# A change to a kernel

A Trainium2 kernel in raw Bass. Each change is traced through the code before it is run; then its result is given, and at the end why.

## The inputs

From the reference program:

~~~python
D_MODEL = 1024
BATCH = 1
SEQ = 256
DEPTH = 2
DEC_BATCH = 1
DEC_SEQ = 64
PAST_LEN = 128
CHUNK = 64
Q_BLOCK = 128
EPS = 1e-6
ROPE_THETA = 10000.0
H_A = 4
DK_A = 48
DV_A = 96
GATE_RANK = 16
GATE_TAU = 16.0
W_B = 256
CONV_W = 3
H_C = 4
D_C = 48
DV_C = 2 * D_C
MIX_WIDTH = H_A * DV_A + W_B + H_C * DV_C
IN_SIZES = (H_A * DK_A, H_A * DK_A, H_A * DV_A, GATE_RANK, H_A * DV_A,
            W_B, W_B, W_B, H_C * 2 * D_C, H_C * 2 * D_C, H_C * DV_C)
N_IN = sum(IN_SIZES)
D_FF = 2816
N_EXPERTS = 8
TOP_K = 2
D_FF_E = 3584
N_DENSE = (DEPTH + 1) // 2
N_MOE = DEPTH // 2
kernel_name = 'hymba_gla_conv_diffattn_streaming_step'
F32 = jnp.float32
_drawn_inputs = setup_inputs
def setup_inputs(seed: int = 0) -> dict:
    key = jax.random.key(seed)
    it = iter(list(jax.random.split(key, 32)))
    def nrm(shape, scale):
        return jax.random.normal(next(it), shape, F32) * scale
    def gain(shape):
        return 1.0 + 0.02 * jax.random.normal(next(it), shape, F32)
    return {
        'x_prompt': nrm((BATCH, SEQ, D_MODEL), 1.0),
        'x_sample': nrm((DEC_BATCH, DEC_SEQ, D_MODEL), 1.0),
        'state_gla': nrm((DEPTH, DEC_BATCH, H_A, DK_A, DV_A), 0.5),
        'state_conv': nrm((DEPTH, DEC_BATCH, CONV_W - 1, W_B), 1.0),
        'cache_k': nrm((DEPTH, DEC_BATCH, PAST_LEN, H_C, 2, D_C), 1.0),
        'cache_v': nrm((DEPTH, DEC_BATCH, PAST_LEN, H_C, DV_C), 1.0),
        'g_mix': gain((DEPTH, D_MODEL)),
        'w_in': nrm((DEPTH, D_MODEL, N_IN), D_MODEL ** -0.5),
        'w_g2': nrm((DEPTH, GATE_RANK, H_A * DK_A), GATE_RANK ** -0.5),
        'b_g2': nrm((DEPTH, H_A * DK_A), 0.1),
        'g_gla': gain((DEPTH, DV_A)),
        'w_conv': nrm((DEPTH, CONV_W, W_B), CONV_W ** -0.5),
        'g_q': gain((DEPTH, D_C)),
        'g_k': gain((DEPTH, D_C)),
        'lambda_q1': nrm((DEPTH, D_C), 0.1),
        'lambda_k1': nrm((DEPTH, D_C), 0.1),
        'lambda_q2': nrm((DEPTH, D_C), 0.1),
        'lambda_k2': nrm((DEPTH, D_C), 0.1),
        'g_sub': gain((DEPTH, DV_C)),
        'w_out': nrm((DEPTH, MIX_WIDTH, D_MODEL), MIX_WIDTH ** -0.5),
        'g_ffn': gain((DEPTH, D_MODEL)),
        'ffn_w_gate': nrm((N_DENSE, D_MODEL, D_FF), D_MODEL ** -0.5),
        'ffn_w_up': nrm((N_DENSE, D_MODEL, D_FF), D_MODEL ** -0.5),
        'ffn_w_down': nrm((N_DENSE, D_FF, D_MODEL), D_FF ** -0.5),
        'w_router': nrm((N_MOE, D_MODEL, N_EXPERTS), D_MODEL ** -0.5),
        'moe_w_gate': nrm((N_MOE, N_EXPERTS, D_MODEL, D_FF_E), D_MODEL ** -0.5),
        'moe_w_up': nrm((N_MOE, N_EXPERTS, D_MODEL, D_FF_E), D_MODEL ** -0.5),
        'moe_w_down': nrm((N_MOE, N_EXPERTS, D_FF_E, D_MODEL), D_FF_E ** -0.5),
    }
def setup_inputs(seed=0):
    import zlib
    import numpy as np
    out = dict(_drawn_inputs(seed))
    spreads = {}
    factors = {'g_gla': 8.863, 'g_sub': 4.133, 'g_ffn': 3.105}
    for name, (base, spread) in spreads.items():
        noise = np.random.default_rng([zlib.crc32(name.encode()), seed]).standard_normal(out[name].shape)
        drawn = base * np.exp(spread * noise) if base else spread * noise
        out[name] = jnp.asarray(drawn.astype(out[name].dtype))
    for name, factor in factors.items():
        out[name] = (out[name] * factor).astype(out[name].dtype)
    return out
~~~

## The kernel

This version passes the check below. Parts that the changes do not touch are left out, as marked.

~~~python
from contextlib import ExitStack
from itertools import zip_longest
import numpy as np
import concourse.bass as bass
from concourse import mybir
F32 = mybir.dt.float32
FR = mybir.dt.float32r
BF = mybir.dt.bfloat16
I32 = mybir.dt.int32
U32 = mybir.dt.uint32
ALU = mybir.AluOpType
ACT = mybir.ActivationFunctionType
AX_X = mybir.AxisListType.X
# ... lines 14 to 17 left out
T = SEQ + DEC
TILES = [(0, 128), (128, 128), (256, 64)]
NT = len(TILES)
CH = 64
CHUNKS = [(0, 0), (0, 64), (1, 0), (1, 64), (2, 0)]
H = 4
# ... lines 24 to 55 left out
def _unit(u, cuts):
    UNITS.append(u)
    for j, c in enumerate(cuts):
        CUTS.append((len(UNITS) - 1, j) + c)
for _l in range(DEPTH):
    for _n, _c in (("kc", KC), ("qc", QC)):
        _unit(("in", _l, _c, 256), [(_n, _l, 0), (_n, _l, 1)])
        _unit(("in", _l, _c + 256, 128), [(_n, _l, 2)])
    for _n, _c in (("qa", QA), ("ka", KA)):
        _unit(("in", _l, _c, 192), [(_n, _l, 0), (_n, _l, 1)])
    for _n, _c in (("vc", VC), ("va", VA)):
        _unit(("in", _l, _c, 256), [(_n, _l, 0), (_n, _l, 1)])
        _unit(("in", _l, _c + 256, 128), [(_n, _l, 2)])
    for _n, _c in (("bb", BB), ("cb", CB), ("hb", HB)):
        _unit(("in", _l, _c, 256), [(_n, _l, 0), (_n, _l, 1)])
    _unit(("in", _l, RA, 256), [("ra", _l, 0), ("ra", _l, 1)])
    _unit(("in", _l, RA + 256, 128), [("ra", _l, 2)])
    for _c in range(2):
        for _j in range(2):
            _unit(("wo", _l, _c, _j), [("wo", _l, _c, 2 * _j), ("wo", _l, _c, 2 * _j + 1)])
    if _l == 0:
# ... lines 77 to 102 left out
assert 2 * NP % PR == 0 and 2 * NP % SR == 0 and PR * PIECE >= RING * SLOT
STRAIGHT = NE // 2 - 1
PSLOT = [6] + [(len(UNITS) + j) % RING for j in range(RING)] + [3, 4, 5]
AWAY = 100000.0
WIDE = FC // 2
GROUPS = [(8 * _g, 4, (2 * _g, 2 * _g + 1)) for _g in range(WIDE)] + [(8 * WIDE, 2, (FC - 1,))]
HT_AT = [_a + 2 * _n + 5 + _i for _a, _n, _ms in GROUPS[:-1] for _i in range(2)] + [4 * FC + 7]
SILU_AT = {_a + _n - 1 + SR: (_a + _n, _ms) for _a, _n, _ms in GROUPS}
GATED_AT = {_a + 2 * _n - 1 + SR: (_a + 2 * _n, _ms) for _a, _n, _ms in GROUPS}
def gate_up(q):
    a, n, ms = GROUPS[min(q // 8, WIDE)]
    up, s = divmod(q - a, n)
    return up, s, ms
X_AT = NP - 3
HEADS = NT * H
FILL = [("vc", 2), ("va", 0), ("va", 1), ("va", 2), ("bb", 0), ("bb", 1), ("cb", 0), ("cb", 1), ("hb", 0), ("hb", 1), ("ra", 0), ("ra", 1)]
Q_FILL = 12
JOBS = {r: [] for r in "CTSOD"}
JOBS["T"] += [("par",)]
for _k in range(KB):
    JOBS[XT_RING[_k]].append(("xt", _k))
JOBS["T"] += [("bcast", 0), ("bcast", 1)]
for _l in range(DEPTH):
    JOBS["C"] += [c[2:] for c in CUTS[KC0[_l]:KC0[_l] + N_IN]]
    JOBS["C"] += [("yc", _l, t) for t in range(NT)]
# ... lines 128 to 143 stand in the diff
    JOBS["D"] += [("U", _l, 0), ("U", _l, 1), ("oa", _l, 2), ("oa", _l, 0), ("oa", _l, 1), ("U", _l, 2)]
    for _o in range(KB):
        JOBS[WO_RING[_o]].append(("wo", _l, _o))
    if _l == 0:
        JOBS["D"] += [("ss", 1), ("R", 1)]
        for _f in range(FB):
            JOBS["C"].append(("g", _f))
            JOBS["T"].append(("u", _f))
        for _o in range(KB):
            JOBS[DN_RING[_o]].append(("dT", _o))
JOBS["S"] += [("xk", t, 0) for t in range(NT)]
JOBS["C"] += [("xk", t, 1) for t in range(NT)]
JOBS["D"] += [("lg",), ("lgr",), ("own",)]
JOBS["T"] += [("rk",), ("cnt",)]
class PsumRing:
    def __init__(self, banks, jobs, full, free):
        self.banks, self.full, self.free = banks, full, free
        self.n = {j: i for i, j in enumerate(jobs)}
        assert len(self.n) == len(jobs)
        self.count = len(jobs)
    def bank(self, job):
        return self.banks[self.n[job] % len(self.banks)]
    def begin(self, pe, job):
        n = self.n[job]
        if n >= len(self.banks):
            pe.wait_ge(self.free, n - len(self.banks) + 1)
        return self.bank(job)
    def filled(self, job):
        return self.n[job] + 1
    emptied = filled
class Steps:
    def __init__(self, eng, sem):
        self.eng, self.sem, self.n = eng, sem, 0
    def __call__(self, ins):
        self.wait(self.mark(ins))
    def mark(self, ins):
        ins.then_inc(self.sem, 1)
        self.n += 1
        return self.n
    def wait(self, n):
        self.eng.wait_ge(self.sem, n)
def build(nc, A, O):
    (y_p, y_s, k_p, v_p, gla_p, conv_p, k_s, v_s, gla_s, conv_s) = O
    hx = nc.dram_tensor("token_rows", (T, D), F32, kind="Internal").ap()
    table = nc.dram_tensor("slot_table", (P * MAXB * NE, 4), F32, kind="Internal").ap()
    with ExitStack() as ctx:
        def sb(name, shape, dt=F32, stack=ctx):
            return stack.enter_context(nc.sbuf_tensor(name, shape, dt))
        def sem(name):
            return ctx.enter_context(nc.semaphore(name))
        banks = [ctx.enter_context(nc.psum_tensor(f"bank{i}", [P, 512], F32)) for i in range(4)]
# ... lines 195 to 201 stand in the diff
        RO = PsumRing(banks[6:7], JOBS["O"], sem("O_full"), sem("O_free"))
        RD = PsumRing(banks[7:8], JOBS["D"], sem("D_full"), sem("D_free"))
        RING_OF = {"C": RC, "T": RT, "S": RS, "O": RO, "D": RD}
        layers = ExitStack()
        xT_lo = sb("xT_lo", [P, KB, T], FR, layers)
        Rb = sb("Rb", [P, T], F32, layers)
        layers.close()
        x = sb("x", [P, NT, D])
        before = ExitStack()
        ring = sb("ring", [P, RING, SLOT], F32, before)
        cut_hi = sb("cut_hi", [P, CR, CUT], FR, before)
        cut_lo = sb("cut_lo", [P, CR, CUT], FR, before)
        CG = sb("CG", [P, DEPTH, 2, NT, DK], F32, before)
        SG = sb("SG", [P, DEPTH, 2, NT, DK], F32, before)
        mixed_ = ExitStack()
        fT = sb("fT", [P, 2, T], F32, mixed_)
        mixed_.close()
        sg = sb("sg", [P, 2, T], F32, before)
        before.close()
        raw = sb("raw", [P, PR * PIECE])
        const = sb("const_sb", [P, CONST_W])
        pcol = sb("pcol", [P, 60])
        bc = sb("bc", [P, 576])
        wga = sb("wga", [P, DEPTH, KB, GR])
# ... lines 226 to 236 left out
        def C(name, rows=P):
# ... lines 238 to 242 left out
        def gcol(norm):
            at = (norm % 2) * 16 + (norm // 2) * 8
            return pcol[:, at:at + 8]
        def wconv(l, j, b):
            at = 32 + l * 6 + j * 2 + b
            return pcol[:, at:at + 1]
# ... lines 249 to 252 left out
        def ycol(w, l, k):
            at = 48 + 6 * w + 3 * l + k
            return pcol[:, at:at + 1]
# ... lines 256 to 267 left out
        S = sb("S", [P, len(CHUNKS) + 1, 2, DV], F32, front)
# ... lines 269 to 305 left out
        nm = mb("nm", [P, 2, 2])
# ... lines 307 to 401 left out
        nm_ready, ratio_ready, am_ready = sem("nm_ready"), sem("ratio_ready"), sem("am_ready")
# ... lines 403 to 413 left out
        heads_order = [("oc", 0), ("oa", 2), ("oa", 0), ("oa", 1), ("oc", 1), ("oc", 2)]
        def rs_slot(l, what, t):
            if what in ("oa", "oc"):
# ... lines 417 to 461 left out
        def _(sp):
# ... lines 463 to 503 left out
            def pair(e, first, begin=False):
                for i in range(2 * NP):
# ... lines 506 to 516 left out
                    else:
                        sp.wait_ge(lo_ready, first + (i + 1))
# ... lines 519 to 542 left out
        def _(pool):
# ... lines 544 to 549 left out
            def rsqrt_scores(slot, rows, t):
                v, r, e = small_ss[0:rows, slot, 0:H], small_rs[0:rows, slot, 0:H], sm0e[0:rows]
                pool.wait_ge(RS.free, RS.emptied(("s", l, H * t + H - 1)))
                step(nc.gpsimd.tensor_tensor(e, sm0[0:rows, t], sm0[0:rows, t], ALU.mult))
                step(nc.gpsimd.tensor_scalar(e, e, EPS * DV, None, ALU.mult))
                pool.wait_ge(ss_ready, ss_count(l, "oc", t))
# ... lines 556 to 623 left out
            def history_out(l):
                pool.wait_ge(RT.free, RT.emptied(("hist", l)))
# ... lines 626 to 632 left out
            for l in range(DEPTH):
# ... lines 634 to 645 left out
                for what, t in heads_order:
                    if (what, t) == ("oc", 1):
# ... lines 648 to 655 left out
                    else:
                        rsqrt_scores(slot, rows, t)
                        if t < 2:
                            pool.wait_ge(RO.free, RO.emptied(("oc", l, t)))
# ... lines 660 to 672 left out
            for t, (t0, rows) in enumerate(TILES):
                pool.wait_ge(RC.free, RC.emptied(("xk", t, 1)))
                pool.wait_ge(RS.free, RS.emptied(("xk", t, 0)))
# ... lines 676 to 690 left out
            def turn(n, first):
                pool.wait_ge(t_full, n * 9 + 2)
                if not first:
# ... lines 694 to 698 left out
                if first:
# ... lines 700 to 720 left out
        def _(act):
# ... lines 722 to 728 left out
            at = 0
            for name in ("g_q", "g_k", "lambda_q1", "lambda_k1", "lambda_q2", "lambda_k2"):
                n = DEPTH * A[name].shape[1]
                act.dma_start(brow[0:1, at:at + n], A[name].rearrange("l d -> (l d)").unsqueeze(0)).then_inc(brow_in, 16)
                at += n
# ... lines 734 to 791 left out
            for l in range(DEPTH):
# ... lines 793 to 809 left out
                def copy_t(job, out, in_):
                    act.wait_ge(RT.full, RT.filled(job))
                    nc.scalar.copy(out, in_).then_inc(RT.free, 1)
                def heads_copy(name, t, out):
                    t0, rows = TILES[t]
                    copy_t((name, l, t), out[:, :, t0:t0 + rows], RT.bank((name, l, t)).rearrange("p (h n) -> p h n", h=H)[:, :, 0:rows])
                def squares_oa(t):
                    rows = TILES[t][1]
                    b = RD.bank(("oa", l, t))[0:rows, 0:H * DV]
                    act.wait_ge(RD.full, RD.filled(("oa", l, t)))
                    if t == 2:
                        act.wait_ge(k_out, 16 * 3 * (l + 1))
                    squares(b, rows)
                    nc.scalar.copy(Ya[0:rows, t], b).then_inc(RD.free, 1)
                def squares_oc(t):
                    rows = TILES[t][1]
                    act.wait_ge(RO.full, RO.filled(("oc", l, t)))
                    squares(RO.bank(("oc", l, t))[0:rows, 0:384], rows)
                    nc.scalar.copy(Yc[0:rows, t], RO.bank(("oc", l, t))[0:rows, 0:384]).then_inc(RO.free, 1)
                def swish(b):
                    act.wait_ge(RC.free, RC.emptied(("ra", l, b)))
                    nc.scalar.activation(sraT[:, b], sraT[:, b], ACT.Silu).then_inc(sra_ready, 1)
                def probs(n):
                    t, h = divmod(n, H)
                    rows, keys = TILES[t][1], [128, 256, 192][t]
# ... lines 835 to 841 stand in the diff
                    last.then_inc(RS.free, 1)
                def probs_T(m):
                    t = m // H
                    rows = TILES[t][1]
                    act.wait_ge(RT.full, RT.filled(("at", l, m)))
                    b = RT.bank(("at", l, m)).rearrange("p (k n) -> p k n", k=4)
                    if t < 2:
                        nc.scalar.copy(aT[:, m % 2, 0:t + 1, :], b[:, 0:t + 1, :]).then_inc(RT.free, 1)
                    else:
                        nc.scalar.copy(aT[:, m % 2, 0, 0:rows], b[:, 0, 0:rows])
                        nc.scalar.copy(aT[0:DEC, m % 2, 1, 0:rows], b[0:DEC, 1, 0:rows]).then_inc(RT.free, 1)
                def decay_exp(out, in_, scale):
                    nc.scalar.activation(out, in_, ACT.Exp, scale=scale).then_inc(exps_ready, 1)
                if l == 0:
                    lambdas()
                else:
                    hi(q0 + 3)
                hi(q0 + 4)
                act.wait_ge(rstd_ready, 4 * l + 2)
                rows_copy("kc", 0, krow)
                hi(q0 + 5)
                rows_copy("kc", 1, krow)
                if l == 0:
                    act.wait_ge(RT.full, RT.filled(("par2",)))
                    nc.scalar.copy(pcol[:, 48:60], RT.bank(("par2",))[:, 0:12]).then_inc(RT.free, 1)
# ... lines 867 to 870 left out
                rows_copy("qc", 0, qrow)
                hi(q0 + 8)
                rows_copy("qc", 1, qrow)
                hi(q0 + 9)
                rows_copy("qc", 2, qrow)
                squares_of("qc", qrow)
                hi(q0 + 10)
                copy_t(("pk", l), pkT[:], RT.bank(("pk", l)).rearrange("p (h n) -> p h n", h=H))
                hi(q0 + 11)
                heads_copy("kt", 0, kT)
                hi(q0 + 12)
                act.wait_ge(RD.free, RD.emptied(("gl", l, 1)))
                step(nc.scalar.activation(e1, z, ACT.Abs))
                step(nc.scalar.activation(e1, e1, ACT.Exp, scale=-1.0))
                nc.scalar.activation(e1, e1, ACT.Ln, bias=1.0).then_inc(ln_ready, 1)
                heads_copy("kt", 1, kT)
                hi(q0 + 13)
                heads_copy("kt", 2, kT)
                heads_copy("qt", 0, qT)
                hi(q0 + 14)
                if l:
                    act.wait_ge(v_out, 16 * 2)
                rows_copy("vc", 0, vc)
                for n in range(HEADS):
                    if n in (9, 10):
# ... lines 896 to 905 stand in the diff
                        decay_exp(ed, ed, 1.0 / 16)
                    if n in (0, 1):
                        rows_copy("vc", n + 1, vc)
                        heads_copy("qt", n + 1, qT)
                    if n in (2, 3, 4):
                        t = n - 2
                        rows = TILES[t][1]
                        copy_t(("kd", l, t), kdn[0:rows, t], RT.bank(("kd", l, t)).rearrange("p (r n) -> p r n", r=2)[0:rows, :, 0:P])
                        rows_copy("va", t, va)
                    if n:
                        hi(q0 + Q_FILL + n + 2)
                    if n == 1:
                        act.wait_ge(d_ready, 2 * l + 2)
                        decay_exp(eq, d1, 1.0 / 16)
                        decay_exp(ek, d1, -1.0 / 16)
                        act.wait_ge(RT.free, RT.emptied(("tok", "vc", l, 2)))
                        act.dma_start(v_p[l, 0].rearrange("(t p) h d -> p t (h d)", p=P), vc[:, 0:2]).then_inc(v_out, 16)
                        act.dma_start(v_s[l, 0].rearrange("t h d -> t (h d)"), vc[0:DEC, 2]).then_inc(v_out, 16)
                    if n == 2:
                        decay_exp(eb, cum, 1.0 / 16)
                w0 = WO0[l]
                def y_high(k):
                    act.wait_ge(ya_gated, NT * l + k + 1)
                    nc.scalar.copy(y_hi[:, k, :], sraT[:, k]).then_inc(yhi_ready, 1)
                swish(0)
                act.wait_ge(RT.full, RT.filled(("hist", l)))
                nc.scalar.copy(hrow, RT.bank(("hist", l))[0:8, 0:P]).then_inc(RT.free, 1)
                probs_T(HEADS - 2)
# ... lines 934 to 937 left out
                probs_T(HEADS - 1)
                hi(w0 + 2)
                swish(2)
                squares_oc(2)
# ... lines 942 to 1022 left out
            act.wait_ge(RS.free, RS.emptied(("wo", 1, WO_RING.rindex("S"))))
            act.wait_ge(k_out, 16 * 3 * DEPTH)
            x_copy(RS, 0, 0)
            x_copy(RS, 1, 0)
# ... lines 1027 to 1029 left out
            x_copy(RS, 2, 0)
# ... lines 1031 to 1039 left out
            def xg_hi(base, first, ks=range(KB)):
                for k in ks:
                    if k % 4 == 0:
                        act.wait_ge(t_full, base + k // 4 + 1)
                    b = tb[(first + k // 4) % 2]
# ... lines 1045 to 1061 left out
            def experts(count, ip, done):
                for i in range(done, count * NP):
# ... lines 1064 to 1105 left out
        def _(dve):
# ... lines 1107 to 1159 left out
            def sum_squares(l, what, t, rows, groups):
                n = ss_count(l, what, t)
                dve.wait_ge(sq_ready, n)
                V.tensor_reduce(small_ss[0:rows, rs_slot(l, what, t), 0:groups],
                                sq[0:rows, (n - 1) % 2, :].rearrange("p (g d) -> p g d", g=groups), AX_X, ALU.add).then_inc(ss_ready, 1)
# ... lines 1165 to 1177 left out
            def lambdas():
# ... lines 1179 to 1182 left out
                V.tensor_reduce(lamt[:], lp, AX_X, ALU.add).then_inc(lam_exp, 1)
# ... lines 1184 to 1188 left out
            for l in range(DEPTH):
# ... lines 1190 to 1268 left out
                for t, (t0, rows) in enumerate(TILES):
                    sum_squares(l, "kc", t, rows, 8)
# ... lines 1271 to 1281 left out
                for t, (t0, rows) in enumerate(TILES):
                    sum_squares(l, "qc", t, rows, 8)
# ... lines 1284 to 1323 left out
                                                 RD.bank(job)[0:rows, H * CH * (t % 2):H * CH * (t % 2) + H * CH])
                    last.then_inc(RD.free, 1)
                ebc = eb.rearrange("p r (c n) -> p r c n", n=CH)
                def state(i):
                    job = ("U", l, i)
                    dve.wait_ge(RD.full, RD.filled(job))
                    for c in ((0, 1), (2, 3), (4,))[i]:
                        U = RD.bank(job)[:, 2 * DV * (c % 2):2 * DV * (c % 2) + 2 * DV].rearrange("p (r d) -> p r d", r=2)
                        if c == 0:
                            if l:
                                dve.wait_ge(st_out, 16 * 4)
                            step(V.tensor_copy(S[:, 0], U))
                            continue
                        prev = 5 if c == 4 else c - 1
                        if c == 4:
                            dve.wait_ge(s0_in, 32 * (l + 1))
                        step(V.scalar_tensor_tensor(out=S[:, c, 0], in0=S[:, prev, 0], scalar=ebc[:, 0, c, CH - 1:CH], in1=U[:, 0],
                                                    op0=ALU.mult, op1=ALU.add))
                        last = V.scalar_tensor_tensor(out=S[:, c, 1], in0=S[:, prev, 1], scalar=ebc[:, 1, c, CH - 1:CH], in1=U[:, 1],
                                                      op0=ALU.mult, op1=ALU.add)
                        if c == 2:
                            step(last)
                    last.then_inc(RD.free, 1)
                    dve.wait_ge(RD.free, RD.emptied(job))
                def most(n):
# ... lines 1349 to 1355 stand in the diff
                    rows, keys = TILES[t][1], [128, 256, 192][t]
                    dve.wait_ge(RS.free, RS.emptied(("s", l, m)))
                    step(V.reciprocal(rc1[0:rows], sm1[0:rows, m % 2:m % 2 + 1]))
                    step(V.tensor_scalar(ratio[0:rows], rc1[0:rows], neglam[0:rows, l:l + 1], sm0[0:rows, t, h:h + 1], ALU.mult, ALU.mult))
                    if m >= 2:
                        dve.wait_ge(RT.full, RT.filled(("at", l, m - 2)))
                    V.scalar_tensor_tensor(out=am[0:rows, m % 2, 0:keys], in0=pe_[0:rows, m % 2, 1, 0:keys], scalar=ratio[0:rows],
                                           in1=pe_[0:rows, m % 2, 0, 0:keys], op0=ALU.mult, op1=ALU.add).then_inc(am_ready, 1)
                    dve.wait_ge(am_ready, HEADS * l + m + 1)
                for n in range(HEADS):
                    job = (FILL[n][0], l, FILL[n][1])
                    if n in (6, 7):
                        state(n - 6)
                    most(n)
                    if n:
                        differ(n - 1)
                    if n == 1:
                        decayed_keys()
                    if n in (4, 5):
                        causal(n - 4)
                    if n:
                        lo(q0 + Q_FILL + n + 1)
                    if n == 0:
                        decays()
# ... lines 1380 to 1388 stand in the diff
                    if n == 10:
                        sum_squares(l, "oa", 1, TILES[1][1], H)
                    if n in (9, 10):
# ... lines 1392 to 1398 stand in the diff
                        by_R(job, bbs[:, job[2]], Rb[:])
                    elif job[0] == "cb":
                        by_R(job, cbs[:, job[2]], R2[:])
                    elif job[0] == "hb":
                        history(job[2])
# ... lines 1404 to 1409 stand in the diff
                    dve.wait_ge(R.full, R.filled(job))
                    V.scalar_tensor_tensor(out=sraT[:, k], in0=R.bank(job)[:, 0:T], scalar=ycol(0, l, k), in1=sraT[:, k],
                                           op0=ALU.mult, op1=ALU.mult).then_inc(R.free, 1)
                    dve.wait_ge(R.free, R.emptied(job))
                    dve.nop().then_inc(ya_gated, 1)
                def y_low(i, k0, k1, src):
                    dve.wait_ge(yhi_ready, 7 * l + i + 1)
                    V.tensor_tensor(y_lo[:, k0:k1, :], src, y_hi[:, k0:k1, :].bitcast(F32), ALU.subtract).then_inc(ylo_ready, 1)
                def yc_low(t):
                    t0, rows = TILES[t]
                    dve.wait_ge(yhi_ready, 7 * l + 5 + t)
                    for k in range(3):
                        last = V.scalar_tensor_tensor(out=y_lo[:, 5 + k, t0:t0 + rows], in0=RC.bank(("yc", l, t))[:, 128 * k:128 * k + rows],
                                                      scalar=ycol(1, l, k), in1=y_hi[:, 5 + k, t0:t0 + rows].bitcast(F32),
                                                      op0=ALU.mult, op1=ALU.subtract)
                    last.then_inc(RC.free, 1)
                differ(HEADS - 1)
                lo(q0 + N_IN + 1)
                y_gated(0, RS)
                y_gated(1, RS)
                by_R(("ra", l, 2), sraT[:, 2], Rb[:])
                y_low(0, 0, 1, sraT[:, 0:1])
                y_low(1, 1, 2, sraT[:, 1:2])
                gated_conv()
                dve.wait_ge(RT.free, RT.emptied(("at", l, HEADS - 1)))
                y_gated(2, RT)
                dve.wait_ge(RO.full, RO.filled(("oc", l, 2)))
                sum_squares(l, "oc", 2, TILES[2][1], H)
# ... lines 1438 to 1440 left out
                dve.wait_ge(rs_ready, rs_slot(l, "oc", 2) + 1)
                V.tensor_tensor(Yc[0:rows, 2].rearrange("p (g d) -> p g d", g=H), Yc[0:rows, 2].rearrange("p (g d) -> p g d", g=H),
                                small_rs[0:rows, rs_slot(l, "oc", 2), 0:H].unsqueeze(2).to_broadcast([rows, H, DV]), ALU.mult).then_inc(yc2_ready, 1)
# ... lines 1444 to 1516 left out
            def xg_lo(first, base, ks=range(KB)):
                for k in ks:
                    if k % 4 == 0:
                        dve.wait_ge(th_ready, base + (first + k // 4 + 1))
                    b = tb[(first + k // 4) % 2]
# ... lines 1522 to 1568 left out
            V.tensor_reduce(cntm[0:1, 0:1], RT.bank(("cnt",))[0:1, 0:NE], AX_X, ALU.max).then_inc(RT.free, 1)
# ... lines 1570 to 1585 left out
            step(V.tensor_reduce(at_rank[:], picked[:], AX_X, ALU.add))
# ... lines 1587 to 1619 left out
            def experts(count, ip, done):
                for i in range(done, count * NP):
# ... lines 1622 to 1662 left out
        def _(pe):
# ... lines 1664 to 1719 left out
            def warm_up(count):
                for _ in range(count):
# ... lines 1722 to 1734 left out
            for l in range(DEPTH):
# ... lines 1736 to 1771 left out
                features(RC, ("qc", l, 2))
                rows_T("qc", 1)
                features(RC, ("qa", l, 0))
                rows_T("qc", 2)
                features(RC, ("qa", l, 1))
                if l == 0:
                    pe.wait_ge(w_small, 16 * 5)
                gate_logits(0)
                pe.wait_ge(past_in, 32 * (l + 1))
                heads_T(("pk", l), 0, pkr)
                features(RC, ("ka", l, 0))
                gate_logits(1)
                pe.wait_ge(rope_ready, 6 * l + 1)
                heads_T(("kt", l, 0), 0, krope[:, 0])
                features(RC, ("ka", l, 1))
                pe.wait_ge(rope_ready, 6 * l + 2)
                heads_T(("kt", l, 1), 1, krope[:, 1])
                features(RC, ("vc", l, 0))
                pe.wait_ge(rope_ready, 6 * l + 3)
                heads_T(("kt", l, 2), 2, krope[:, 2])
                def first_queries():
                    pe.wait_ge(rope_ready, 6 * l + 4)
                    heads_T(("qt", l, 0), 0, qrope[:, 0])
                features(RC, ("vc", l, 1), None, first_queries)
                rows_T("vc", 0)
# ... lines 1797 to 1803 stand in the diff
                    if t < 2:
                        keys = P * (t + 1)
                        return mm(b[:, c, 0:keys], q, kT[ends, h, 0:keys], True, True)
                    mm(b[0:rows, c, 0:PAST], q, pkT[ends, h, :], True, True)
                    return mm(b[0:rows, c, PAST:PAST + DEC], q, kT[ends, h, SEQ:T], True, True)
                def decayed_T(t):
                    t0, rows = TILES[t]
                    b = RT.begin(pe, ("kd", l, t))
                    for r in range(2):
                        last = tr(b[0:rows, 256 * r:256 * r + 128], ed[:, r, t0:t0 + rows], P)
                    last.then_inc(RT.full, 1)
                def inner(i, across):
                    if across:
                        step.wait(step.n)
                        b = RD.bank(("att", l, i))
                    else:
                        b = RD.begin(pe, ("att", l, i))
                    for t in ((0, 1), (2,))[i]:
                        t0, rows = TILES[t]
                        for r in range(2):
                            for c in range(rows // CH):
                                a, p0 = t0 + CH * c, CH * c
                                q0 = HW - p0 if across else p0
                                o = H * CH * (t % 2) + CH * (2 * r + q0 // HW)
                                last = mm(b[p0:p0 + CH, o:o + CH], ek[q0:q0 + DK, r, a:a + CH], eq[q0:q0 + DK, r, a:a + CH], True, True)
# ... lines 1829 to 1847 left out
                def recurrent(t, across):
# ... lines 1849 to 1853 left out
                    for c in range(rows // CH):
# ... lines 1855 to 1859 left out
                        if before >= 0:
                            for h in range(H):
                                r, q0 = h // 2, HW * (h % 2)
                                if across == (q0 != p0):
                                    work.append((b[p0:p0 + CH, DV * h:DV * h + DV], qb[q0:q0 + DK, r, a:a + CH], S[q0:q0 + DK, before, r, :]))
                        turns.append([(m, not across and i == 0, i == len(work) - 1 and across == (before >= 0)) for i, m in enumerate(work)])
                    for pair in zip_longest(*turns):
                        for turn in pair:
                            if turn is not None:
                                (o, lhsT, rhs), start, stop = turn
                                last = mm(o, lhsT, rhs, start, stop)
                    if across:
                        last.then_inc(RD.full, 1)
                    else:
                        step.mark(last)
                def attended(m):
                    t, h = divmod(m, H)
                    rows = TILES[t][1]
                    pe.wait_ge(RT.free, RT.emptied(("at", l, m)))
                    b = RO.begin(pe, ("oc", l, t)) if h == 0 else RO.bank(("oc", l, t))
                    vs = [[(vc[:, 0], P)], [(vc[:, 0], P), (vc[:, 1], P)], [(pv, P), (vc[:, 2], DEC)]][t]
                    for i, (v, nk) in enumerate(vs):
                        last = mm(b[0:rows, DV * h:DV * h + DV], aT[0:nk, m % 2, i, 0:rows], v[0:nk, DV * h:DV * h + DV], i == 0, i == len(vs) - 1)
                    if h == H - 1:
                        last.then_inc(RO.full, 1)
                def differ_T(m):
                    t = m // H
                    rows = TILES[t][1]
                    pe.wait_ge(am_ready, HEADS * l + m + 1)
                    b = RT.begin(pe, ("at", l, m))
# ... lines 1890 to 1912 stand in the diff
                        heads_T(("qt", l, n + 1), n + 1, qrope[:, n + 1])
                    if n in (2, 3, 4):
                        pe.wait_ge(gk_ready, 2 * l + 1)
                        decayed_T(n - 2)
                        rows_T("va", n - 2)
                    if n in (3, 4):
                        pe.wait_ge(gk_ready, 2 * l + 2)
                        inner(n - 3, False)
                    if n in (5, 6, 10):
                        if n == 5:
                            pe.wait_ge(RT.free, RT.emptied(("tok", "va", l, 2)))
                        update(*{5: (0, 0), 6: (1, 2), 10: (2, 4)}[n])
                    if n in (7, 8, 9):
                        if n == 7:
                            pe.wait_ge(qb_ready, l + 1)
                            pe.wait_ge(s0_in, 32 * (l + 1))
                        recurrent((n - 5) % 3, False)
                def ya_T(R, k):
                    pe.wait_ge(y_normed, 5 * l + 4)
                    b = R.begin(pe, ("ya", l, k))
                    for t, (t0, rows) in enumerate(TILES):
                        last = tr(b[:, t0:t0 + rows], Ya[0:rows, t, P * k:P * k + P], rows)
                    last.then_inc(R.full, 1)
                def yc_T(t):
                    t0, rows = TILES[t]
                    if t < 2:
                        pe.wait_ge(y_normed, 5 * l + (1, 5)[t])
                    else:
                        pe.wait_ge(yc2_ready, l + 1)
                    b = RC.begin(pe, ("yc", l, t))
                    for k in range(3):
                        last = tr(b[:, P * k:P * k + rows], Yc[0:rows, t, P * k:P * k + P], rows)
                    last.then_inc(RC.full, 1)
                def history_T():
                    pe.wait_ge(hist_ready, l + 1)
                    tr(RT.begin(pe, ("hist", l))[0:8, 0:P], hcol, P).then_inc(RT.full, 1)
                history_T()
# ... lines 1950 to 1957 stand in the diff
                ya_T(RT, 2)
                yc_T(0)
                yc_T(1)
                attended(HEADS - 1)
                def y_ready(k):
                    if k < 5:
                        pe.wait_ge(ylo_ready, 4 * l + (1, 2, 4, 3, 3)[k])
                    else:
                        pe.wait_ge(RC.free, RC.emptied(("yc", l, 2)))
                def wo_cut(c, m, between=None):
                    rows_cut(WO0[l] + NWO * c + m, WO_RING, [("wo", l, o) for o in range(KB)], c, 2 * m, m == NWO - 1,
                             lambda k: y_hi[:, k, :], lambda k: y_lo[:, k, :], y_ready, between)
                wo_cut(0, 0)
                wo_cut(0, 1, lambda: yc_T(2))
                wo_cut(0, 2)
                wo_cut(0, 3)
                wo_cut(1, 0)
                wo_cut(1, 1)
                wo_cut(1, 2)
                if l:
                    def x_rows(R, t, half):
                        t0, rows = TILES[t]
                        Rx, job = norm_end(3, 4 * half + 3)
                        pe.wait_ge(Rx.free, Rx.emptied(job))
# ... lines 1982 to 1985 left out
                    x_rows(RS, 0, 0)
                    x_rows(RS, 1, 0)
# ... lines 1988 to 2008 left out
            def filler(count):
                for _ in range(count):
# ... lines 2011 to 2015 left out
            x_rows(RS, 2, 0)
# ... lines 2017 to 2022 left out
            pe.wait_ge(RO.free, RO.count)
# ... lines 2024 to 2040 left out
            def xg_T(first, base, halves=range(2)):
                for i in halves:
                    if base is None:
                        pe.wait_ge((x0_left, x0_right)[i], 1)
                    else:
                        pe.wait_ge(t_free, base + (first + i - 1))
                    for k in range(4):
                        last = tr(tb[(first + i) % 2][:, 128 * k:128 * k + 128], xg[:, 512 * i + 128 * k:512 * i + 128 * k + 128], P)
                    last.then_inc(t_full, 1)
            pe.wait_ge(G_ready, 1)
            pe.wait_ge(RS.free, RS.count)
            pe.wait_ge(RC.free, RC.count)
            pe.wait_ge(RT.free, RT.count)
# ... lines 2054 to 2060 left out
            def experts(count, ip, first=False):
                for i in range(count * NP):
                    h, q = divmod(i, NP)
                    if first and i == 3:
# ... lines 2065 to 2071 left out
                    if first and i == 0:
                        pe.wait_ge(th_ready, 1)
                    elif first and i == 2:
# ... lines 2075 to 2081 left out
                    if q == 4 * FC:
                        if first and h == 0:
                            pe.wait_ge(RO.free, RO.count)
# ... lines 2085 to 2089 left out
                    if j < 2 * FC:
                        n, w = 4 // len(ms), 512 * len(ms)
                        outs = [banks[2 * up + (FC * h + m) % 2][:] for m in ms]
                        for k in range(n):
# ... lines 2094 to 2096 left out
                            if first and i == 0:
# ... lines 2098 to 2100 left out
                        if first and i == 0:
# ... lines 2102 to 2107 left out
                        if first and i == 0:
# ... lines 2109 to 2158 left out
def _constants():
    c = np.zeros((P, CONST_W + MAXB * NE * 4), np.float32)
    def at(name):
# ... lines 2162 to 2164 left out
    at("ident")[:] = np.eye(P)
    at("tri")[:] = p[:, None] < p[None, :]
    at("ones")[:] = 1
    at("scan")[:] = np.arange(T) % CH != 0
    half = DK // 2
    freq = np.float32(10000.0) ** (-np.arange(half, dtype=np.float32) / np.float32(half))
    for t, (t0, rows) in enumerate(TILES):
# ... lines 2172 to 2174 left out
        at("cc")[:, t * DK:(t + 1) * DK] = np.concatenate([cos, cos], 1)
        at("ss")[:, t * DK:(t + 1) * DK] = np.concatenate([-sin, sin], 1)
        at("tok")[:, t] = t0 + p
    at("iota8")[:] = np.arange(8)
    at("slot")[:] = np.arange(MAXB * P)
    at("attm")[:] = np.tile((p % CH)[:, None] <= np.arange(CH)[None, :], (1, H))
    at("qscale")[:, 0] = np.where(p % HW < DK, SC, 1.0)
    late = np.arange(P) >= CH
    for t in range(2):
        at("kpad")[:, 2 * t + t] = np.where(late, -1e30, 0.0)
        at("qpad")[:, 2 * t + t] = ~late
# ... lines 2186 to 2197 left out
~~~

## The check

Each version is built for the chip and then run in the instruction-level simulator with its race detector on. The run must end, and the outputs must be finite and agree with the reference within bounds. A version can fail by a data race, a semaphore race, a deadlock, NaN or inf, wrong values, a read of memory that it has not written, or a refusal by the build. The simulator fills memory that was never written with NaN and refuses most reads of bytes that still belong to an earlier tile. The race detector takes semaphore waits and drains, with what follows from them, as order. Queue order serves between TensorE's matmuls and transposes, except in the row-tile case below; on another engine it does not order a compute instruction's write after an earlier compute instruction's read, whatever the distance. It also counts as data races, when nothing orders them, two engines on one PSUM bank and 32-partition quadrant, reads included; two matmuls from different row tiles of one tiling mode into one bank and quadrant; and two Pool instructions in which different Q7 cores both read or both write the same 16 partitions, the cores being counted from each operand's start partition. A wait on an engine's compute instruction covers its earlier compute instructions. Most reads of SBUF or PSUM bytes last written under another tensor's name are refused, padding included.

## Change 1, to the kernel above

~~~diff
--- before.py
+++ after.py
@@ -128,16 +128,14 @@
     JOBS["T"] += [("tok", "kc", _l, 0), ("tok", "kc", _l, 1)] + [("par2",)] * (_l == 0) + [("tok", "kc", _l, 2)]
     JOBS["T"] += [("tok", "qc", _l, c) for c in range(3)]
     JOBS["T"] += [("pk", _l), ("kt", _l, 0), ("kt", _l, 1), ("kt", _l, 2), ("qt", _l, 0), ("tok", "vc", _l, 0)]
-    for _n in range(HEADS + 2):
-        if _n == HEADS:
-            JOBS["T"].append(("hist", _l))
-        if _n >= 2:
-            JOBS["T"].append(("at", _l, _n - 2))
+    for _n in range(HEADS):
+        if _n % 2 and _n >= 3:
+            JOBS["T"] += [("at", _l, _n - 3), ("at", _l, _n - 2)]
         if _n in (0, 1):
             JOBS["T"] += [("tok", "vc", _l, _n + 1), ("qt", _l, _n + 1)]
         if _n in (2, 3, 4):
             JOBS["T"] += [("kd", _l, _n - 2), ("tok", "va", _l, _n - 2)]
-    JOBS["T"].append(("ya", _l, 2))
+    JOBS["T"] += [("hist", _l), ("at", _l, HEADS - 2), ("at", _l, HEADS - 1), ("ya", _l, 2)]
     JOBS["S"] += [("s", _l, n) for n in range(HEADS)] + [("ya", _l, 0), ("ya", _l, 1)]
     JOBS["O"] += [("oc", _l, t) for t in range(NT)]
     JOBS["D"] += [("ss", 2 * _l)] * _l + [("R", 2 * _l), ("gl", _l, 0), ("gl", _l, 1), ("att", _l, 0), ("att", _l, 1)]
@@ -195,7 +193,7 @@
         score_banks = ctx.enter_context(nc.psum_tensor("bank45", [P, 2, 512], F32))
         banks += [score_banks[:, 0], score_banks[:, 1]]
         banks += [ctx.enter_context(nc.psum_tensor(f"bank{i}", [P, 512], F32)) for i in (6, 7)]
-        scores_of = score_banks[:, :, 0:256]
+        scores_of = [score_banks[:, :, 256 * (n % 2):256 * (n % 2) + 256] for n in range(HEADS)]
         RC = PsumRing(banks[0:2], JOBS["C"], sem("C_full"), sem("C_free"))
         RT = PsumRing(banks[2:4], JOBS["T"], sem("T_full"), sem("T_free"))
         RS = PsumRing(banks[4:6], JOBS["S"], sem("S_full"), sem("S_free"))
@@ -835,7 +833,7 @@
                     act.wait_ge(nm_ready, HEADS * l + n + 1)
                     if n >= 2:
                         act.wait_ge(am_ready, HEADS * l + n - 1)
-                    s = scores_of
+                    s = scores_of[n]
                     for c in range(2):
                         last = nc.scalar.activation(pe_[0:rows, n % 2, c, 0:keys], s[0:rows, c, 0:keys], ACT.Exp, bias=nm[0:rows, n % 2, c:c + 1],
                                                     accum_out=sm1[0:rows, n % 2:n % 2 + 1] if c else sm0[0:rows, t, h:h + 1])
@@ -896,10 +894,11 @@
                         squares_oa(n - 9)
                     if n == 8:
                         squares_oa(2)
-                    if n >= 2:
+                    if n % 2 and n >= 3:
+                        probs_T(n - 3)
                         probs_T(n - 2)
-                    if n in (6, 10):
-                        squares_oc((n - 6) // 4)
+                    if n in (7, 11):
+                        squares_oc((n - 7) // 4)
                     probs(n)
                     if n == 0:
                         act.wait_ge(d_ready, 2 * l + 1)
@@ -1349,7 +1348,7 @@
                     t = n // H
                     rows, keys = TILES[t][1], [128, 256, 192][t]
                     dve.wait_ge(RS.full, RS.filled(("s", l, n)))
-                    V.tensor_reduce(nm[0:rows, n % 2], scores_of[0:rows, :, 0:keys], AX_X, ALU.max,
+                    V.tensor_reduce(nm[0:rows, n % 2], scores_of[n][0:rows, :, 0:keys], AX_X, ALU.max,
                                     negate=True).then_inc(nm_ready, 1)
                 def differ(m):
                     t, h = divmod(m, H)
@@ -1380,9 +1379,8 @@
                         rope("qc", 2)
                     if n == 2:
                         decayed_pairs()
-                    if n == 7:
+                    if n == 8:
                         sum_squares(l, "oc", 0, TILES[0][1], H)
-                    if n == 8:
                         sum_squares(l, "oa", 2, TILES[2][1], H)
                     if n == 9:
                         sum_squares(l, "oa", 0, TILES[0][1], H)
@@ -1392,7 +1390,6 @@
                         convolve(n - 9)
                     if n == 11:
                         state(2)
-                        sum_squares(l, "oc", 1, TILES[1][1], H)
                     if job[0] in ("vc", "va"):
                         to_rows(job)
                     elif job[0] == "bb":
@@ -1404,6 +1401,7 @@
                     else:
                         by_R(job, sraT[:, job[2]], Rb[:])
                 lo(q0 + N_IN)
+                sum_squares(l, "oc", 1, TILES[1][1], H)
                 def y_gated(k, R):
                     job = ("ya", l, k)
                     dve.wait_ge(sra_ready, 3 * l + k + 1)
@@ -1797,7 +1795,7 @@
                 def scores(n, c):
                     t, h = divmod(n, H)
                     t0, rows = TILES[t]
-                    b = scores_of
+                    b = scores_of[n]
                     q0 = HW * c
                     ends = slice(q0, q0 + DK + 2)
                     q = qT[ends, h, t0:t0 + rows]
@@ -1890,23 +1888,36 @@
                     for i, nk in enumerate([[128], [128, 128], [128, 64]][t]):
                         last = tr(b[0:nk, 128 * i:128 * i + rows], am[0:rows, m % 2, 128 * i:128 * i + nk], rows)
                     last.then_inc(RT.full, 1)
-                for n in range(HEADS):
-                    if n % H == 0:
+                def pair_scores(first, count):
+                    for n in range(first, first + count):
                         pe.wait_ge(RT.free, RT.emptied(("qt", l, n // H)))
-                    pe.wait_ge(RS.free, RS.n["s", l, n])
-                    scores(n, 0)
-                    scores(n, 1).then_inc(RS.full, 1)
+                    pe.wait_ge(RS.free, RS.n["s", l, first])
+                    for n in range(first, first + count):
+                        scores(n, 0)
+                        last = scores(n, 1)
+                    last.then_inc(RS.full, count)
+                def crossing(n):
                     if n in (4, 5):
                         inner(n - 4, True)
                     if n in (6, 7):
                         update(n - 6, 2 * (n - 6) + 1)
                     if n in (8, 9, 10):
                         recurrent((n - 6) % 3, True)
-                    if n >= 2:
-                        differ_T(n - 2)
-                    if n >= 3:
-                        attended(n - 3)
+                for n in range(HEADS):
+                    if n == 0:
+                        pair_scores(0, 1)
+                    if n % 2:
+                        pair_scores(n, 2 if n < HEADS - 1 else 1)
+                        crossing(n)
+                        if n >= 5:
+                            attended(n - 5)
+                            attended(n - 4)
+                        if n >= 3:
+                            differ_T(n - 3)
+                            differ_T(n - 2)
                     features(RC, (FILL[n][0], l, FILL[n][1]))
+                    if n % 2 == 0:
+                        crossing(n)
                     if n in (0, 1):
                         rows_T("vc", n + 1)
                         pe.wait_ge(rope_ready, 6 * l + 5 + n)
@@ -1950,8 +1961,9 @@
                 pe.wait_ge(RS.free, RS.emptied(("s", l, HEADS - 1)))
                 ya_T(RS, 0)
                 ya_T(RS, 1)
+                attended(HEADS - 4)
+                attended(HEADS - 3)
                 differ_T(HEADS - 2)
-                attended(HEADS - 3)
                 features(RC, ("ra", l, 2))
                 differ_T(HEADS - 1)
                 attended(HEADS - 2)
~~~

### Trace

1. Hunks in order.
- JOBS["T"]: `("at", n-3), ("at", n-2)` are listed at odd n from 3; `hist`, `at 10`, `at 11`, `ya 2` come at the end. This is the order of the RT ring (banks 2, 3).
- `scores_of` becomes a list of 12 views, each covering both banks 4 and 5, columns 0:256 for even n and 256:512 for odd n.
- ACT `probs` reads `scores_of[n]`. ACT issues `probs_T` in pairs at odd n. `squares_oc` moves from n = 6, 10 to n = 7, 11.
- DVE `most` reads `scores_of[n]`. The `oc 0` sum moves from n = 7 to n = 8, and the `oc 1` sum moves past the loop.
- PE `scores` writes `scores_of[n]`. `pair_scores` covers two heads with one `RS.full` increment of 2. `crossing` runs before `features` at odd n and after it at even n. `attended` and `differ_T` run in pairs.
- PE tail: `attended(8)`, `attended(9)`, then `differ_T(10)`.

2. Shape of the halves. Each bank holds 512 fp32 columns. Even heads use 0:256 and odd heads 256:512 of both banks. The largest `keys` is 256, and for t = 2 the columns written are 0:128 and 128:192. Every view fits, and each matmul output stays in one bank. The two heads of a pair therefore have disjoint bytes but the same two banks and shared partition quadrants.

3. RT order. PE at n = 3 issues `differ_T(0)`, `differ_T(1)`, then `decayed_T(1)` and `rows_T("va", 1)`. The list at n = 3 gives at 0, at 1, kd 1, va 1. ACT at n = 3 runs `probs_T(0)`, `probs_T(1)`, then `kd 1`, `va 1`. At the end PE runs `history_T`, `differ_T(10)`, `differ_T(11)`, `ya_T(RT, 2)`, as listed. Ring order holds.

4. Could `aT` be overwritten while PE reads it? Both slots are refilled by `probs_T(2)` and `probs_T(3)` at ACT n = 5. PE n = 5 issues `attended(0)`, `attended(1)` ahead of `differ_T(2)`, `differ_T(3)`, and ACT waits for `RT.filled(("at", l, m))`. A wait on PE's later instruction covers the earlier ones. At the tail `attended(8)`, `attended(9)` precede `differ_T(10)`. This closes.

5. `RS.full` and `RS.free` counts. With l = 0, `pair_scores(0, 1)` waits for 0 and adds 1. `pair_scores(1, 2)` waits for `RS.free` >= 1 and adds 2, giving 3. `pair_scores(3, 2)` waits for 3, meaning heads 0 to 2 are emptied. `pair_scores(11, 1)` waits for 11. PE thus never writes either bank while an earlier head is being read, and the increment sits on the last matmul of the pair, so no reader starts while PE still writes. PE against readers is ordered.

6. Reader against reader: can DVE read head 2 while ACT reads head 1? Both lie in banks 4 and 5. DVE `most(2)` has one wait: `dve.wait_ge(RS.full, RS.filled(("s", l, n)))`, value 3, reached by the same increment that released `most(1)`. ACT `probs(1)` starts after `nm_ready` = 2, which `most(1)` gives, and reads `s[0:rows, c, 0:keys]` with two activations.

7. Earlier code had an implicit order: PE waited `RS.free` >= `RS.n["s", l, n]` per head, so `RS.full` for n + 1 implied that `probs(n)` was done. That order now exists only across a pair boundary. Inside the pair it must come from another DVE wait between `most(1)` and `most(2)`.

8. The DVE waits between them, at n = 1. `differ(0)` waits for `RS.emptied(("s", l, 0))`, which is `probs(0)`, not `probs(1)`. The wait for head 1 is in `differ(1)`, which follows `most(2)`. `decayed_keys()` is left out, and it may wait on ACT's `exps_ready`, so pair (1, 2) is not decided by printed lines alone.

9. A middle pair, n = 3 and 4, has no such call at n = 3. After `most(3)`: `differ(2)` waits `RS.emptied` of head 2 and `RT.filled(("at", l, 0))`, given by PE's `differ_T(0)` at n = 3. PE's `differ_T(1)` needs `am_ready` 2, from DVE n = 2. `lo(q0 + Q_FILL + n + 1)` is `lo(q0 + 16)`; ACT does `hi(q0 + 16)` at n = 2, after `probs(2)` and before `probs(3)`. `to_rows` for `FILL[3]` = va 2 takes an RC bank filled by PE's `features`, whose cut is q0 + 15, already made high and low earlier. None of these visibly follows `probs(3)`.

10. Through PE, does `features` at n = 3 wait on anything ACT does after `probs(3)`? Before it PE has `pair_scores(3, 2)`, which needs head 2 emptied, and the two `differ_T`, whose `RT.begin` can reach no further than ACT's `probs_T` or copies issued ahead of `probs(3)`. No chain to `probs(3)` appears.

11. So DVE's `most(4)` reads banks 4 and 5, partitions 0 to 127, columns 0:256, unordered with ACT's `probs(3)` reading columns 256:512 of those banks. The Trainium skill's page on PSUM says that two different engines in one bank and quadrant at the same time collide, ScalarE read against VectorE read and disjoint columns included. The race detector counts it too. The pair (5, 6) has `state(0)` before `most(6)`, but that waits for U 0 from PE, not for `probs(5)`.

12. `nm` and `am` slots: `most(4)` rewrites `nm[:, 0]` read by `probs(2)`; `RS.full` for pair (3, 4) needs head 2 emptied, so this is ordered. `probs(n)` still waits `am_ready` for n - 2 before rewriting `pe_`.

13. Deadlock test. PE n = 3 needs `probs(2)`, which needs `most(2)` and `differ(0)`, both reachable. DVE `state(0)` at n = 6 waits U 0, now finished by `crossing(6)` after `features(6)`. That features call needs low cut q0 + 18, made by DVE at n = 5, and an RC bank emptied at n = 4. No cycle shows. ACT's `squares_oc(0)` at n = 7 waits `attended(3)`, which PE issues at n = 7 ahead of `differ_T(4)`.

14. Sum order. ACT squares in the order oc 0, oa 2, oa 0, oa 1, oc 1; DVE sums in the same order, which matches `heads_order`. This agrees.

15. Weighing: waits, counts and ring orders hold, and values would be right were reads not colliding. The one fault is the lost order between `probs(n)` and `most(n + 1)` inside a pair on banks 4 and 5, repeated over several pairs in each layer. Left-out waits could hide it in some pairs, though hardly in all. The forecast is a PSUM bank conflict reported as a data race.

Verdict before the run: it fails with a data race (chance of passing: 6 in 100).

### Result

The version failed with a data race.

~~~text
PsumBankConflict: PSUM bank conflict (core 0): DVE READ(bank45) and the earlier Activation READ(bank45) both use PSUM bank 4, partitions 0-31, and nothing orders them: the earlier instruction is Activation instruction #85 and engine DVE is only synchronized with Activation instructions through #80.
Prior Instruction I-2097 : ACT Activation wait:S[nm_ready]>=2 out=[dt.float32@pe_set+512:[[1024, 128], [1, 128]], dt.float32@sm0_set+1:[[12, 128], [1, 1]]] in=[dt.float32@bank45_set+256:[[1024, 128], [1, 128]], dt.float32@nm_set+2:[[4, 128], [1, 1]], 1, 0] func=ActivationFunctionType.Exp 
Current Instruction I-4903 : DVE TensorReduce wait:S[S_full]>=5 out=[dt.float32@nm_set:[[4, 128], [1, 2]]] in=[dt.float32@bank45_set:[[1024, 128], [512, 2], [1, 128]]] op=AluOpType.max axis=AxisListType.X negate=True  update:S[nm_ready]++1
~~~

## Trying a fix

Steps 6, 7 and 11 found this fault. ACT's read at `bank45_set+256`, waiting `nm_ready` >= 2, is `probs(1)`; DVE's read into `nm` slot 0 is `most(2)`, the pair step 8 left open. DVE is synchronized through #80, short of #85. `most` needs `probs(n - 1)`'s `RS.free` count.

~~~diff
--- before.py
+++ after.py
@@ -1349,4 +1349,5 @@
                     rows, keys = TILES[t][1], [128, 256, 192][t]
                     dve.wait_ge(RS.full, RS.filled(("s", l, n)))
+                    dve.wait_ge(RS.free, RS.n["s", l, n])
                     V.tensor_reduce(nm[0:rows, n % 2], scores_of[n][0:rows, :, 0:keys], AX_X, ALU.max,
                                     negate=True).then_inc(nm_ready, 1)
~~~

The new wait puts every `most(n)` after `probs(n - 1)`, and `nm_ready` already puts `probs(n)` after `most(n)`, so the two readers alternate. No cycle follows: `differ(n - 1)` waits for the same count directly afterwards, and `probs(n - 1)` needs nothing from `most(n)`. The next `RS.free` increment comes after the wait. The remaining risk is a second fault, in the moved `crossing` calls or in lines left out, that the first one hid. Chance of passing: 84 in 100.

The patched version passed the check.

The pass confirms the missing order as the only fault this check met; no chip run was made. The wait cures it, and all printed merges and moves stay. It gives up only the overlap of DVE's reduction of a pair's second head with ACT's read of the first. At odd n it repeats what PE's wait before `pair_scores` already ensures. No further printed place needs mending, and no moved hunk was tested alone.

## Why change 1 failed

The rule: two engines may not be unordered on one PSUM bank and 32-partition quadrant, reads included, even at disjoint columns. The check and the Trainium skill's page on PSUM both state it. Before the change, `pe.wait_ge(RS.free, RS.n["s", l, n])` ahead of every head protected these lines.

On a chip, overlapping reads would do harm: the same page measures ScalarE-read against VectorE-read as `PSUM_COLLISION`, with readers mostly getting wrong data.

The trace in hindsight. Steps 6, 7 and 11 decided it.

Step 5's values are wrong for layer 0 in "waits for 0", "giving 3", "waits for `RS.free` >= 1", "waits for 3" and "waits for 11". The message's `S_full>=5` for head 2 shows two earlier jobs on the S ring, so the first wait is for 2, the next for 3 and giving 5, and the later ones for 5 and 13. Step 6's "value 3" is likewise 5. Step 11's "columns 256:512" is too wide: head 3 has t = 0 and 128 keys, so `probs(3)` reads columns 256:384 of each bank.

Step 8 left pair (1, 2) open because `decayed_keys()` is not printed; the message settles it. The pair (3, 4) of steps 9 to 11 is likely the same fault, not run to that point. The ordering and deadlock checks in steps 3, 4, 13 and 14 agree with the pass of the patched version.

To carry over. When per-item waits are merged so that one semaphore increment releases two items in column halves of the same PSUM banks and 32-partition quadrants, check that one engine's access to the second item is still ordered against another engine's access to the first, reads included; disjoint columns do not separate them.
